# A change to a kernel

A Trainium2 kernel in raw Bass. Each change is traced through the code before it is run; then its result is given, and at the end why.

## The inputs

From the reference program:

~~~python
D_MODEL = 1024
BATCH = 1
SEQ = 256
DEPTH = 2
GRID_W = 64
CTX_LEN = 256
N_MIXERS = 4
EPS = 1e-6
ROPE_THETA = 10000.0
Q_BLOCK = 128
FNET_GROUPS = 8
FNET_GROUP_DIM = D_MODEL // FNET_GROUPS
DIFF_HEAD_DIM = 64
DIFF_HEADS = D_MODEL // (2 * DIFF_HEAD_DIM)
HGRN_EXPAND = 128
HGRN_HEADS = D_MODEL // HGRN_EXPAND
HGRN_HEAD_V = D_MODEL // HGRN_HEADS
HGRN_FORGET_DIM = HGRN_HEADS * HGRN_EXPAND
HGRN_CHUNK = 64
GQA_HEAD_DIM = 128
GQA_Q_HEADS = D_MODEL // GQA_HEAD_DIM
GQA_KV_HEADS = 2
GQA_GROUP = GQA_Q_HEADS // GQA_KV_HEADS
D_FF = -(-8 * D_MODEL // (3 * 256)) * 256
N_FNET_LAYERS = len(range(0, DEPTH, N_MIXERS))
N_DIFF_LAYERS = len(range(1, DEPTH, N_MIXERS))
N_HGRN_LAYERS = len(range(2, DEPTH, N_MIXERS))
N_GQA_LAYERS = len(range(3, DEPTH, N_MIXERS))
DEPTH_2 = 1
N_META = 16
MLA_HEADS = 8
MLA_NOPE = 128
MLA_ROPE = 64
MLA_V = 128
MLA_Q_RANK = 256
MLA_KV_RANK = 256
MLA_WIDTH = MLA_HEADS * MLA_V
ROPE_BASE = 10000.0
NA_HEADS = 16
NA_HEAD_DIM = 64
def setup_inputs(seed=0):
    out = dict(first_inputs(seed))
    for name, value in second_inputs(seed + 1).items():
        if name != "x":
            out[name + "_2"] = value
    return out
def setup_inputs(seed=0):
    import zlib
    import numpy as np
    out = dict(_drawn_inputs(seed))
    spreads = {}
    factors = {'fnet_b_out': 7.473,
     'diff_q_gain': 8.0,
     'diff_k_gain': 8.0,
     'diff_lambda': 2.975,
     'diff_subln_gain': 5.308,
     'norm_w_2': 5.962,
     'q_lat_norm_w_2': 8.0,
     'kv_lat_norm_w_2': 8.0,
     'mla_qn_w_2': 8.0,
     'mla_qpe_w_2': 8.0,
     'mla_kn_w_2': 8.0,
     'mla_kpe_w_2': 8.0,
     'na_q_norm_w_2': 8.0,
     'na_k_norm_w_2': 8.0,
     'na_meta_bias_2': 3.872}
    for name, (base, spread) in spreads.items():
        noise = np.random.default_rng([zlib.crc32(name.encode()), seed]).standard_normal(out[name].shape)
        drawn = base * np.exp(spread * noise) if base else spread * noise
        out[name] = jnp.asarray(drawn.astype(out[name].dtype))
    for name, factor in factors.items():
        out[name] = (out[name] * factor).astype(out[name].dtype)
    return out
~~~

## The kernel

This version passes the check below. Parts that the changes do not touch are left out, as marked.

~~~python
import math
from contextlib import ExitStack
import numpy as np
import concourse.bass as bass
from concourse import mybir
F32 = mybir.dt.float32
F32R = mybir.dt.float32r
ACT = mybir.ActivationFunctionType
ALU = mybir.AluOpType
AX_X = mybir.AxisListType.X
P = 128
D = 1024
KD = D // P
L = 256
LC = 256
NT = L + LC
GRID_W = 64
ROWS = L // GRID_W
# ... lines 19 to 24 left out
N_META = 16
L2 = L + N_META
MLA_HEADS, MLA_NOPE, MLA_ROPE, MLA_V, MLA_RANK = 8, 128, 64, 128, 256
NA_HEADS, NA_DIM, NA_WIN_R, NA_WIN_C = 16, 64, 8, 16
# ... lines 29 to 32 left out
AHEAD = SPLIT_SLOTS
SLAB = 2048
HALF = SLAB // 2
IN_QLAT, IN_KVLAT, IN_KPE, IN_GMLA = 0, 256, 512, 576
# ... lines 37 to 42 stand in the diff
    half = np.kron(np.eye(2), np.ones((64, 64)))
    rot = np.zeros((P, P))
    for m in range(P):
        if m % 64 < 32:
# ... lines 47 to 60 left out
    col = np.tile(np.arange(GRID_W, dtype=f32), ROWS)
    ang = np.concatenate([row[:, None] * inv, col[:, None] * inv], -1).astype(f32).T
    ang_d = np.tile(ang, (4, 1))
    inv = (f32(10000.0) ** (-(np.arange(0, MLA_ROPE, 2, dtype=f32) / f32(MLA_ROPE)))).astype(f32)
    pos = np.concatenate([np.arange(N_META, L2), np.arange(N_META)]).astype(f32)
# ... lines 66 to 71 left out
    return {
        "ident": eye, "ones": np.ones((P, P)), "half": half, "rot": rot,
        "cos_d": np.cos(ang_d), "sin_d": np.sin(ang_d), "cos_m": np.cos(ang_m), "sin_m": np.sin(ang_m),
        "mask": mask, "fold": (np.arange(P)[:, None] % 2 == np.arange(2)) & (np.arange(P)[:, None] < 4),
        "dft_g": dft_g, "cos_l": cos_l, "nsin_l": nsin_l,
    }
# ... lines 78 to 83 stand in the diff
PAR_ROWS = {"norm_gain": 4 * KD, "fnet_b": KD, "norm_w": KD, "q_lat": 2, "kv_lat": 2, "subln": 1, "dq": 1,
            "dk": 1, "qn": 1, "kn": 1, "qpe": 1, "kpe": 1, "naq": 1, "nak": 1, "lam_a": 1, "lam_b": 1,
            "c": KD, "c_ctx": KD}
PAR_AT = {}
for _name, _n in PAR_ROWS.items():
    PAR_AT[_name] = sum(PAR_ROWS[x] for x in list(PAR_ROWS)[:list(PAR_ROWS).index(_name)])
N_PAR = sum(PAR_ROWS.values())
N_ADA = 2 * 6 * KD
# ... lines 92 to 99 stand in the diff
        at += n
# ... lines 101 to 106 stand in the diff
        def sb(name, shape, dt=F32):
            return ctx.enter_context(nc.sbuf_tensor(name, shape, dt))
        def sem(name):
# ... lines 110 to 112 left out
        x_ctx = sb("x_ctx", [P, KD, LC])
        x_meta = sb("x_meta", [P, KD, N_META])
        HW = L2 + L
# ... lines 116 to 123 left out
        tab = sb("tab", [P, KEPT])
        ex = sb("ex", [P, 2, 2, 512])
# ... lines 126 to 128 left out
        t1 = sb("t1", [P, L2])
# ... lines 130 to 143 left out
        meta_b = sb("meta_b", [P, NA_HEADS * N_META])
        subg = sb("subg", [P, 1])
        T, at = {}, 0
        for name in list(TABLE_COLS)[:N_KEPT]:
            T[name] = tab[:, at:at + TABLE_COLS[name]]
            at += TABLE_COLS[name]
        def view(at, n, pattern=None, **kw):
            v = big[:, at:at + n]
            return v.rearrange(pattern, **kw) if pattern else v
        xin = view(0, 4096, "p (t d) -> p t d", t=4)
        h32 = view(4096, 4096, "p (k n) -> p k n", k=KD)
        uv = view(8192, 2048, "p (s t c) -> p s t c", s=2, t=4)
        dft_g = view(10240, 2 * P)
        cos_l = view(10240 + 2 * P, 2 * L, "p (t n) -> p t n", t=2)
        nsin_l = view(10240 + 2 * P + 2 * L, 2 * L, "p (t n) -> p t n", t=2)
        dq = view(0, 2048, "p (h n) -> p h n", h=8)
        dk = view(2048, 4096, "p (h n) -> p h n", h=8)
        dv = view(6144, 4096, "p (t e) -> p t e", t=4)
        qn = view(0, 2048, "p (h n) -> p h n", h=8)
        qp = view(2048, 2048, "p (h n) -> p h n", h=8)
        kn = view(4096, 8 * L2, "p (h n) -> p h n", h=8)
        kp = view(6272, L2)
        mv = view(6544, 3072, "p (t e) -> p t e", t=3)
        mg = view(9616, 2048, "p (h n) -> p h n", h=8)
# ... lines 168 to 178 stand in the diff
        s_rows = sem("rows_landed")
        s_tab = sem("tables_landed")
        s_xin = sem("x_landed")
# ... lines 182 to 184 left out
        used = sem("half_used")
        s_turn = sem("turned")
# ... lines 187 to 195 left out
        s_sq = sem("norm_squared")
# ... lines 197 to 213 left out
        s_as = sem("act_split")
# ... lines 215 to 220 left out
        s_ucp = sem("unit_copied")
# ... lines 222 to 245 left out
        def positive(eng, s, value):
            if type(value) is int and value <= 0:
                return
            eng.wait_ge(s, value)
        def raw_half(at):
            g, half = divmod(at, 2)
            v = raw[:, g % RAW_SLOTS, :]
            if G["ffn0_out"] <= g < G["ffn0_out"] + 11 or G["ffn1_out"] <= g < G["ffn1_out"] + 11 \
                    or g >= G["out2"]:
# ... lines 255 to 262 stand in the diff
            _, n, k = raw_half(at)
            v = which[:, at % SPLIT_SLOTS, 0:n]
            return v.rearrange("p (k n) -> p k n", k=k) if k > 1 else v
# ... lines 266 to 273 left out
        def load_slab(sp, g, at, src, k, n):
            positive(sp, split, 2 * (g - RAW_SLOTS + 1))
            sp.dma_start(raw[:, at % RAW_SLOTS, 0:k * n].rearrange("p (k n) -> p k n", k=k),
                         src.rearrange("(k p) n -> p k n", p=P)).then_inc(landed[at % RAW_SLOTS], 16)
# ... lines 278 to 291 left out
        def mod_parts(layer, n, ctx_too):
# ... lines 293 to 295 left out
            if ctx_too:
                parts.append((lambda k: x_ctx[:, k, :], L, LC, lambda k: gsc[:, layer, n, k, 1:2],
                              lambda k: ada[:, layer, sec * KD + k, 1:2]))
            return parts
        NORMS = {
# ... lines 301 to 311 left out
        BASE, SPLIT_BASE, at = {}, {}, 0
# ... lines 313 to 332 left out
        def norm_rstd(act, link, name):
            tiles, dim, parts, _, _ = NORMS[name]
# ... lines 335 to 341 left out
        def norm_round(act, name):
            tiles, _, parts, hi, _ = NORMS[name]
            for k in range(tiles):
                act.wait_ge(s_mul, BASE[name] + k + 1)
                at = 0
                for _, off, w, _, shift in parts:
                    ins = nc.scalar.activation(hi[:, k, off:off + w], nrm[:, k % 2, at:at + w], ACT.Identity,
                                               bias=shift(k) if shift else 0.0)
# ... lines 350 to 357 left out
        def norm_dve(dve, name):
            tiles, _, parts, hi, lo = NORMS[name]
            b, sb_ = BASE[name], SPLIT_BASE[name]
            dve.wait_ge(s_rstd, ORDER.index(name) + 1)
# ... lines 362 to 372 left out
            def shifted(k):
# ... lines 374 to 377 left out
                for _, off, w, _, shift in parts:
                    src = nrm[:, k % 2, at:at + w]
                    if hi is None:
                        ins = nc.vector.tensor_scalar(h32[:, k, off:off + w], src, shift(k), None, ALU.add)
                    else:
                        ins = nc.vector.scalar_tensor_tensor(
                            out=lo[:, k, off:off + w], in0=src, scalar=shift(k) if shift else 0.0,
# ... lines 385 to 392 left out
        def norm_sum(pe, name, k):
            tiles, _, parts, _, _ = NORMS[name]
            pe.wait_ge(s_sq, BASE[name] + k + 1)
            for bank, a, b in SUMS[name]:
                ins = nc.tensor.matmul(ps[:, bank, 0:b - a], T["ones"], sq[:, k % 2, a:b], start=(k == 0),
# ... lines 398 to 402 left out
        def unit(kind, q, k, col, cols, width, frees, **kw):
            return dict(kind=kind, q=q, k=k, col=col, cols=cols, w=width, frees=frees, **kw)
        def seg(dst, a, b):
            return (dst, a, b)
        DIFF_UNITS, LAT_UNITS, GATE_UNITS, MLA_UNITS, NA_UNITS = [], [], [], [], []
        for h in range(8):
            DIFF_UNITS.append(unit("head", 2 * G["diff_k"] + h, KD, 0, P, NT, 1,
                                   red="half", dim=64, gain="dk", rope=("cos_d", "sin_d", L),
                                   out=[seg(dk[:, h, L:NT], L, NT)], dst=dk[:, h, 0:L]))
        for h in range(8):
            DIFF_UNITS.append(unit("head", 2 * G["diff_q"] + h, KD, 0, P, L, 1,
                                   red="half", dim=64, gain="dq", rope=("cos_d", "sin_d", L), out=[],
                                   dst=dq[:, h, :]))
        for s in range(4):
# ... lines 417 to 446 stand in the diff
            NA_UNITS.append(unit("head", 2 * G["naq"] + m, KD, 0, P, L, 1, red="half",
                                 dim=64, gain="naq", rope=None, out=[seg(nq[:, m, :], 0, L)]))
        for m in range(8):
            NA_UNITS.append(unit("head", 2 * G["nak"] + m, KD, 0, P, L2, 1, red="half",
# ... lines 451 to 461 stand in the diff
        n_unit = n_head = n_rope = n_copy = n_mid = 0
        for phase in PHASES:
            for u in phase:
# ... lines 465 to 468 left out
                if u["kind"] == "head":
                    u["h"] = n_head
                    n_head += 1
                    if u["rope"]:
# ... lines 473 to 478 left out
        ROPED = [u for u in ALL_UNITS if u.get("rope")]
        def unit_out(u):
            bank = u["u"] % 3
            if u["kind"] == "token":
# ... lines 483 to 489 left out
        def unit_start(pe, u, first_of_half):
            if first_of_half:
                pe.wait_ge(split, u["q"] + 1)
            if u["u"] >= 3:
                v = ALL_UNITS[u["u"] - 3]
                if v["kind"] == "head":
                    pe.wait_ge(s_unrm, v["h"] + 1)
                else:
                    pe.wait_ge(s_ucp, v["c"] + 1)
        def unit_tile(u, k):
            mh, ml = (ah, al) if "src" in u else (hh, hl)
            off = u.get("src", 0)
            o = unit_out(u)
            q = u["q"]
            first, last = k == 0, k == u["k"] - 1
            if u["kind"] == "token":
                tok = slice(u["tok"], u["tok"] + u["w"])
                if u["col"] is None:
                    def cols(w):
                        return tile_of(w, q, 2, 512)[:, k, :].rearrange("p (h two e) -> p h two e", h=2,
                                                                        two=2)[:, :, 1, :]
                else:
                    def cols(w):
                        at = (q - 1) % SPLIT_SLOTS
                        return w[:, at:at + 2, k * P:(k + 1) * P]
                oo = o.rearrange("p (h e) -> p h e", h=2)
                nc.tensor.matmul(oo, mh[:, k, tok], cols(wh), start=first, stop=False)
                nc.tensor.matmul(oo, mh[:, k, tok], cols(wl), start=False, stop=False)
                ins = nc.tensor.matmul(oo, ml[:, k, tok], cols(wh), start=False, stop=last)
            elif q == 2 * G["kpe"] + 1:
                at = q - 1 + k // 4
                m = slice(off, off + u["w"])
# ... lines 522 to 528 stand in the diff
                ins = product(o, whv[:, k, c], wlv[:, k, c], mh[:, k, m], ml[:, k, m], first, last)
            if last:
                if u["frees"]:
                    ins.then_inc(used, u["frees"])
                else:
                    ins.then_inc(s_unit, 1)
        def units_pe(pe, phase, h_base=None, before=0):
            for i in range(len(phase) + 2):
                if i == 0 and h_base is not None:
                    for u in phase[:2]:
                        unit_start(pe, u, True)
                    for k in range(KD):
                        pe.wait_ge(s_h, h_base + k + 1)
                        for u in phase[:2]:
                            unit_tile(u, k)
                elif before <= i < len(phase) and (i > 1 or h_base is None):
                    unit_start(pe, phase[i], i == 0 or phase[i - 1]["q"] != phase[i]["q"])
                    for k in range(phase[i]["k"]):
                        unit_tile(phase[i], k)
                if 1 <= i <= len(phase) and phase[i - 1]["kind"] == "head":
                    u = phase[i - 1]
                    h, m = u["h"], u["cols"]
                    pe.wait_ge(s_usq, h + 1)
                    positive(pe, s_urs, h - 1)
                    nc.tensor.matmul(ps[0:m, 3 + h % 2, 0:u["w"]], T[u["red"]][0:m, 0:m],
                                     sq[0:m, h % 2, 0:u["w"]], start=True, stop=True).then_inc(s_usum, 1)
                if 2 <= i and phase[i - 2].get("rope"):
                    u = phase[i - 2]
                    m, w = u["cols"], u["rope"][2]
                    pe.wait_ge(s_unrm, u["h"] + 1)
                    positive(pe, s_urdy, u["r"] - 1)
                    nc.tensor.matmul(ps[0:m, 5 + u["r"] % 2, 0:w], T["rot"][0:m, 0:m],
                                     nrm[0:m, u["h"] % 2, 0:w], start=True, stop=True).then_inc(s_urot, 1)
        def units_act(act, link, phase):
            for i in range(len(phase) + 1):
                if i < len(phase):
                    u = phase[i]
                    unit_done(act, u)
                    if u["kind"] == "head":
# ... lines 568 to 570 left out
                    else:
                        f = ACT.Silu if u["kind"] == "silu" else ACT.Copy
                        nc.scalar.activation(u["dst"], unit_out(u), f).then_inc(s_ucp, 1)
                    if u["frees"]:
                        round_next(act, u["q"] + 1 - u["frees"], u["frees"])
                if i >= 1 and phase[i - 1]["kind"] == "head":
# ... lines 577 to 580 left out
                    link(nc.scalar.activation(rstd[0:m, 1, 0:w], ps[0:m, 3 + u["h"] % 2, 0:w], ACT.Ln,
                                              bias=eps_c[0:m, 0:1], scale=1.0 / u["dim"]))
                    nc.scalar.activation(rstd[0:m, 0, 0:w], rstd[0:m, 1, 0:w], ACT.Exp,
                                         scale=-0.5).then_inc(s_urs, 1)
        def units_dve(dve, link, phase):
            for i in range(len(phase) + 2):
# ... lines 587 to 605 left out
                if i >= 2 and phase[i - 2].get("rope"):
                    u = phase[i - 2]
                    m = u["cols"]
                    cos, sin, w = u["rope"]
# ... lines 610 to 616 left out
                    nc.vector.tensor_tensor(u["dst"], t1[0:m, 0:w], tile, ALU.add).then_inc(s_urdy, 1)
            done = [u for u in phase if u.get("rope")]
            if done:
                dve.wait_ge(s_urdy, done[-1]["r"] + 1)
        def chunk_plan(keys):
            return [(a, min(P, keys - a)) for a in range(0, keys, P)]
        ATT = {
            "diff": dict(heads=8, maps=2, keys=NT, scale=DIFF_DIM ** -0.5, pair=1),
            "mla": dict(heads=8, maps=1, keys=L2, scale=(MLA_NOPE + MLA_ROPE) ** -0.5, pair=1),
            "na": dict(heads=16, maps=1, keys=L2, scale=NA_DIM ** -0.5, pair=2),
        }
        step_base = head_base = group_base = map_base = 0
        for name, a in ATT.items():
            a.update(name=name, steps=2 * a["heads"], s0=step_base, h0=head_base, g0=group_base, m0=map_base)
            a["groups"] = a["heads"] // a["pair"]
# ... lines 632 to 635 left out
        def scores_of(a, h, t, c):
            q = slice(t * P, (t + 1) * P)
            if a["name"] == "diff":
                r = slice(64 * c, 64 * c + 64)
                return [(dq[r, h, q], dk[r, h, :])]
            if a["name"] == "mla":
                return [(qn[:, h, q], kn[:, h, :]), (qp[0:MLA_ROPE, h, q], kp[0:MLA_ROPE, :])]
            r = slice(64 * (h % 2), 64 * (h % 2) + 64)
            off = N_META if t == 0 else 0
            return [(nq[r, h // 2, q], nkx[r, h // 2, off:off + L2])]
        def chunks_of(a, t):
            if a["name"] == "na" and t == 1:
# ... lines 648 to 656 stand in the diff
            return ps[:, 6 + f % 2, 0:L]
        def att_pe(pe, a, tail=None):
            for i in range(a["steps"] + 6):
                if i < a["steps"]:
                    h, t = divmod(i, 2)
                    if i >= 2:
                        if a["name"] == "na":
# ... lines 664 to 666 left out
                    for c in range(a["maps"]):
                        pairs = scores_of(a, h, t, c)
                        for j, (w, m) in enumerate(pairs):
                            ins = nc.tensor.matmul(ps[:, score_bank(a, i, c), 0:a["keys"]], w, m,
                                                   start=(j == 0), stop=(j == len(pairs) - 1))
                    ins.then_inc(s_sc, 1)
                if i % 2 == 1 and 0 <= (i - 5) // 2 < a["heads"]:
                    h = (i - 5) // 2
                    f = h // a["pair"]
                    pe.wait_ge(s_trc, a["s0"] + 2 * h + 2)
                    if h % a["pair"] == 0:
                        positive(pe, s_on, a["g0"] + f - 1)
                    part = P // a["pair"]
                    row = h % a["pair"] * part
# ... lines 681 to 687 stand in the diff
                if 2 <= i < a["steps"] + 2:
                    j0 = i - 2
                    pe.wait_ge(s_w, a["s0"] + j0 + 1)
# ... lines 691 to 697 left out
        def sub_sum(pe, a, h):
            pe.wait_ge(s_osq, h + 1)
            nc.tensor.matmul(ps[:, 6 + h % 2, L:2 * L], T["ones"], sq[:, h % 2, 0:L], start=True,
                             stop=True).then_inc(s_osum, 1)
        def att_act(act, link, a):
            diff = a["name"] == "diff"
            for i in range(a["steps"] + 10):
                if i < a["steps"]:
                    for c in range(a["maps"]):
                        act.wait_ge(s_mx, a["s0"] + i + 1)
                        src = ex[:, i % 2, 1, 0:a["keys"]] if a["name"] == "na" else \
                            ps[:, score_bank(a, i, c), 0:a["keys"]]
                        positive(act, s_tr, a["s0"] + i - 1)
                        nc.scalar.activation(ex[:, i % 2, c, 0:a["keys"]], src, ACT.Exp,
                                             bias=nm[:, i % 2, c:c + 1],
                                             accum_out=sm[:, i % 2, c:c + 1]).then_inc(s_ex, 1)
                if 2 <= i < a["steps"] + 2:
                    j0 = i - 2
                    h, t = divmod(j0, 2)
                    act.wait_ge(s_tr, a["s0"] + j0 + 1)
                    if h >= 2:
# ... lines 719 to 728 stand in the diff
                if diff and i % 2 == 1 and 0 <= (i - 5) // 2 < a["heads"]:
                    h = (i - 5) // 2
                    act.wait_ge(s_pv, a["h0"] + h + 1)
                    positive(act, s_osum, h - 1)
                    nc.scalar.activation(sq[:, h % 2, 0:L], o_psum(a, h), ACT.Square).then_inc(s_osq, 1)
                if diff and i % 2 == 0 and 0 <= (i - 6) // 2 < a["heads"]:
# ... lines 735 to 737 left out
                    link(nc.scalar.activation(rstd[:, 1, 0:L], ps[:, 6 + h % 2, L:2 * L], ACT.Ln, bias=eps_c[:, 0:1],
# ... lines 739 to 741 left out
                f, rest = divmod(i - (8 if diff else 2 * a["pair"] + 4), 2 * a["pair"])
                if rest == 0 and 0 <= f < a["groups"]:
                    o_round(act, a, f)
        def o_out(a, f, which):
            return which[:, f, L2:L2 + L] if a["name"] == "mla" else which[:, f, 0:L]
# ... lines 747 to 753 left out
        def att_dve(dve, link, mark, a):
            diff, na = a["name"] == "diff", a["name"] == "na"
            n = a["keys"]
# ... lines 757 to 759 left out
            def weights(i, inverted):
                j = i % 2
                dve.wait_ge(v_ch, inverted)
                if diff:
# ... lines 764 to 774 left out
            for i in range(a["steps"] + 10):
                if i < a["steps"]:
                    dve.wait_ge(s_sc, a["s0"] + i + 1)
                    if na:
# ... lines 779 to 781 left out
                        nc.vector.tensor_tensor(ex[:, i % 2, 1, 0:n], ps[:, score_bank(a, i, 0), 0:n],
                                                bias[:, h % 2, off:off + n], ALU.add).then_inc(s_sb, 1)
# ... lines 784 to 806 left out
                else:
                    per = 2 * a["pair"]
                    f, rest = divmod(i - per - 3, per)
                    if rest == 0 and 0 <= f < a["groups"]:
                        dve.wait_ge(s_pv, a["h0"] + a["pair"] * (f + 1))
# ... lines 812 to 824 left out
        def outproj_pe(pe, halves, n, base, norm, first_wait, between=None, before=()):
# ... lines 826 to 850 left out
        def _(sp):
            def load(g, src, k, n):
                load_slab(sp, g, g, src, k, n)
            sp.dma_start(rows[0:N_PAR, P:2 * P], d["params"]).then_inc(s_rows, 16)
            sp.dma_start(tab[:, 0:FIRST], d["tables"][:, 0:FIRST]).then_inc(s_rows, 16)
            sp.dma_start(rows[0:N_ADA, 0:P], d["b_ada"]).then_inc(s_rows, 16)
            for s in range(24):
                if s == RAW_SLOTS:
# ... lines 859 to 861 left out
                    sp.dma_start(h32[0:N_META, 0:2, :].rearrange("p a b -> p (a b)"), d["meta_tokens_2"])\
                        .then_inc(s_xin, 16)
                load(G["ada0"] + s, d["w_ada"][0, :, s * 256:(s + 1) * 256], KD, 256)
            for m in range(0, KD, 2):
                load(FNET_OUT_Q[m] // 2, d["fnet_w_out"][0, :, m * P:(m + 2) * P], KD, 256)
                if m in (2, 4):
                    load(FNET_OUT_Q[m] // 2 + 1, d["w_ada"][1, :, (m - 2) * P:m * P], KD, 256)
            def ffn0_turn(i):
                g = G["ffn0_in"]
                for j, (w, lay, col) in enumerate(((d["ffn_w_in"], 0, i * 256), (d["w_ada"], 1, i * 512 + 512),
                                                   (d["ffn_w_in"], 0, i * 256 + D_FF),
                                                   (d["w_ada"], 1, i * 512 + 768))):
                    load_slab(sp, g + 4 * i + j, g + j, w[lay, :, bass.ds(col, 256)], KD, 256)
# ... lines 875 to 886 left out
            for g, col in ((G["diff_k"], D), (G["diff_q"], 0), (G["diff_v"], 2 * D)):
                for s in range(4):
                    load(g + s, d["diff_w_in"][0, :, col + s * 256:col + (s + 1) * 256], KD, 256)
            for s in range(4):
                load(G["diff_out"] + s, d["diff_w_out"][0, :, s * 256:(s + 1) * 256], KD, 256)
# ... lines 892 to 895 left out
            ffn1(0, 0, G["ffn1_in"])
            with sp.Fori(0, 5) as i:
                for t in range(2):
# ... lines 899 to 915 stand in the diff
                load(G["out2"] + s, d["w_out_2"][0, s * 256:(s + 1) * 256, :], 2, D)
            for t in range(2):
                sp.wait_ge(s_fo, t + 1)
# ... lines 919 to 922 left out
        def _(pool):
            pool.wait_ge(s_xin, 48)
            pool.dma_start(tab[:, FIRST:], d["tables"][:, FIRST:]).then_inc(s_tab, 16)
            pool.dma_start(big[:, 10240:10240 + FOURIER], d["fourier"]).then_inc(s_tab, 16)
            pool.dma_start(meta_b[:, :], d["meta_bias"].to_broadcast([P, NA_HEADS * N_META])
                           if False else bass.AP(tensor=d["meta_bias"].tensor, offset=0,
                                                 ap=[[0, P], [1, NA_HEADS * N_META]])).then_inc(s_metab, 16)
            pool.wait_ge(s_metab, 16)
            pool.wait_ge(s_tab, 32)
            pool.wait_ge(s_on, ATT["mla"]["g0"] + ATT["mla"]["groups"])
            flat = NA_HEADS * REL_R * REL_C
            for half in range(2):
                first = flat - 1 - (NA_HEADS - 1) * REL_R * REL_C - (NA_WIN_R - 1 - 2 - half) * REL_C \
                    - (NA_WIN_C - 1) - (RUN - 1)
                pool.dma_start(runs[64 * half:64 * half + 64, :, :],
                               bass.AP(tensor=d["rel_bias_rev"].tensor, offset=first,
                                       ap=[[1, 64], [REL_R * REL_C, NA_HEADS], [1, RUN]])).then_inc(s_runs, 16)
            pool.wait_ge(s_runs, 32)
            for h in range(NA_HEADS):
# ... lines 942 to 948 stand in the diff
                    nc.gpsimd.tensor_copy(bias[:, s, c:c + N_META], meta_b[:, h * N_META:(h + 1) * N_META])
                nc.gpsimd.tensor_tensor(
                    bias[:, s, N_META:N_META + SLOTS_R * GRID_W].rearrange("p (j c) -> p j c", j=SLOTS_R),
                    run, mask, ALU.add).then_inc(s_bias, 1)
        @block.scalar
        def _(act):
# ... lines 955 to 971 left out
            for k in range(KD):
                act.wait_ge(s_turn, 3 + k)
                nc.scalar.activation(x_ctx[:, k, :], ps[:, 2 + k % 2, 0:LC], ACT.Copy).then_inc(s_turn_a, 1)
# ... lines 975 to 1000 left out
            for m, q in enumerate(FNET_OUT_Q):
# ... lines 1002 to 1005 left out
                nc.scalar.activation(ex[:, m % 2, 0, :], ps[:, m % 4, :], ACT.Identity, scale=1.0,
                                     bias=par_of("fnet_b", m)).then_inc(s_opa, 1)
# ... lines 1008 to 1018 left out
            def act_round(layer, k, at, n, q0):
                if type(k) is not int or k >= 2:
# ... lines 1021 to 1047 left out
                for k in range(2):
                    act_round(layer, k, k, n, q0)
            def ffn0_turn(i, at):
                for j in range(8):
# ... lines 1052 to 1058 stand in the diff
                ffn0_turn(i, q)
            ffn0_turn(10, q + 80)
            ffn_out(0, G["ffn0_out"], NT, "diff")
            units_act(act, link, DIFF_UNITS)
            att_act(act, link, ATT["diff"])
# ... lines 1064 to 1072 left out
            def ffn1_turn(i, at):
                first = i * 4 + q1
                for j in range(4):
# ... lines 1076 to 1082 stand in the diff
                for t in range(2):
                    ffn1_turn(2 * i + 1 + t, q1 + 4 + 4 * t)
            for t in (9, 10):
# ... lines 1086 to 1091 stand in the diff
            units_act(act, link, MLA_UNITS)
            att_act(act, link, ATT["mla"])
            units_act(act, link, NA_UNITS)
            exp_and_ln()
            att_act(act, link, ATT["na"])
            round_next(act, 2 * G["out2"], 16)
# ... lines 1098 to 1102 left out
        def _(dve):
# ... lines 1104 to 1118 left out
            for gain, scale in (("dq", ATT["diff"]["scale"]), ("qn", ATT["mla"]["scale"]),
                                ("qpe", ATT["mla"]["scale"]), ("naq", ATT["na"]["scale"])):
                link(nc.vector.tensor_scalar(par_of(gain), par_of(gain), scale, None, ALU.mult))
# ... lines 1122 to 1187 left out
            for m, q in enumerate(FNET_OUT_Q):
# ... lines 1189 to 1191 left out
                add_gated(ex[:, m % 2, 0, :], 0, 2, m, LC, L, x_ctx, 1).then_inc(s_x, 1)
# ... lines 1193 to 1202 left out
            def act_split(layer, k, at, n, q0):
                dve.wait_ge(s_ar, k + (layer * KF + 1))
                nc.vector.tensor_tensor(al[:, at % 2, 0:n], big[:, bass.ds(k * n, n)],
                                        ah[:, at % 2, 0:n].bitcast(F32), ALU.subtract).then_inc(s_as, 1)
            def ffn_out(layer, g0, n):
# ... lines 1208 to 1213 left out
                for k in range(2):
                    act_split(layer, k + 2, k, n, q0)
                    split_next(dve, q0 + k)
                with dve.Fori(0, 2) as i:
                    for j in range(8):
                        act_split(layer, i * 8 + (j + 4), j, n, q0)
                        split_low(dve, i * 8 + (q0 + 2 + j + AHEAD), q0 + 2 + j + AHEAD)
                for k in range(18, 20):
                    act_split(layer, k + 2, k, n, q0)
                    split_next(dve, q0 + k)
                for m in range(KD):
# ... lines 1225 to 1229 left out
                    if layer == 0:
                        ins = add_gated(ps[:, m, :], layer, 5, m, LC, L, x_ctx, 1)
# ... lines 1232 to 1235 left out
            def ffn0_turn(i, at):
                for j in range(8):
                    split_low(dve, i * 8 + (q + j + AHEAD), at + j + AHEAD)
                    if j in (4, 5):
# ... lines 1240 to 1246 stand in the diff
            ffn0_turn(0, q)
            with dve.Fori(1, 10) as i:
                ffn0_turn(i, q)
# ... lines 1250 to 1252 left out
            norm_dve(dve, "diff")
            units_dve(dve, link, DIFF_UNITS)
            att_dve(dve, link, mark, ATT["diff"])
# ... lines 1256 to 1263 left out
            def ffn1_turn(i, at):
                first = i * 4 + q1
                for j in range(4):
# ... lines 1267 to 1275 stand in the diff
                    ffn1_turn(2 * i + 1 + t, q1 + 4 + 4 * t)
            for t in (9, 10):
                ffn1_turn(t, q1 + 4 * t)
            ffn_out(1, G["ffn1_out"], L)
            dve.wait_ge(s_x, X_FFN1 + KD)
            norm_dve(dve, "second")
            units_dve(dve, link, LAT_UNITS)
            norm_dve(dve, "lat")
            units_dve(dve, link, GATE_UNITS)
            units_dve(dve, link, MLA_UNITS)
            att_dve(dve, link, mark, ATT["mla"])
            units_dve(dve, link, NA_UNITS)
            att_dve(dve, link, mark, ATT["na"])
            split_next(dve, 2 * G["out2"], 16)
# ... lines 1290 to 1294 left out
        def _(pe):
# ... lines 1296 to 1300 left out
            for c in range(2):
                ins = nc.tensor.matmul(ps[:, 3 - 2 * c, c:c + 1], T["ones"][64 * c:64 * c + 64, :],
                                       sml[64 * c:64 * c + 64, 0:1], start=True, stop=True)
            ins.then_inc(s_turn, 1)
            def ada_slab(at, half, q):
                pe.wait_ge(split, q + 2)
                for k in range(KD):
                    for w in (wh, wl):
                        ins = nc.tensor.matmul(
                            ps[0:4, 6, half * 256:(half + 1) * 256].rearrange("p (h e) -> p h e", h=2),
                            condr[:, k, :], w[:, at % SPLIT_SLOTS:at % SPLIT_SLOTS + 2, k * P:(k + 1) * P],
                            start=(k == 0 and w is wh), stop=(k == KD - 1 and w is wl))
# ... lines 1313 to 1447 left out
            def ffn0_turn(i, h_base=None):
# ... lines 1449 to 1451 left out
                if h_base is None:
# ... lines 1453 to 1460 left out
            ffn_out(0, G["ffn0_out"], NT, "diff")
            pe.wait_ge(s_x, X_FFN0 + KD)
            units_pe(pe, DIFF_UNITS, BASE["diff"])
            pe.wait_ge(s_urdy, 16)
            pe.wait_ge(s_ucp, 16)
            steps = ATT["diff"]["steps"]
# ... lines 1467 to 1469 left out
            def diff_tail(i):
                if i in (steps + 1, steps + 3):
                    pe.wait_ge(s_ex, ATT["diff"]["maps"] * steps)
                    for m in range(i - steps - 1, i - steps + 1):
                        outproj_part(pe, diff_out[m], m, range(5), L, head_split)
            att_pe(pe, ATT["diff"], diff_tail)
            outproj_pe(pe, diff_out, L, X_DIFF, "ffn1", head_split,
                       before=[(m, k) for m in range(4) for k in range(5)])
# ... lines 1478 to 1485 left out
            with pe.Fori(0, 5) as i:
                for t in range(2):
                    ffn1_turn(2 * i + 1 + t, q1 + 4 + 4 * t)
# ... lines 1489 to 1501 stand in the diff
                    pe.wait_ge(s_ex, a["m0"] + a["steps"])
                    u = NA_UNITS[i - a["steps"]]
                    unit_start(pe, u, True)
                    for k in range(KD):
                        unit_tile(u, k)
            att_pe(pe, ATT["mla"], mla_tail)
            units_pe(pe, NA_UNITS, before=3)
            pe.wait_ge(s_unrm, max(u["h"] for u in NA_UNITS if u["kind"] == "head") + 1)
            pe.wait_ge(s_ucp, NA_UNITS[-1]["c"] + 1)
            def out_half(k):
                q = 2 * G["out2"] + k
# ... lines 1513 to 1521 left out
                for t in range(2):
                    at = (L2 + t * P) if k < 8 else t * P
# ... lines 1524 to 1534 left out
            def na_tail(i):
                if i == ATT["na"]["steps"] + 1:
                    pe.wait_ge(s_ex, map_base)
                    out_half(0)
            att_pe(pe, ATT["na"], na_tail)
# ... lines 1540 to 1575 left out
~~~

## The check

Each version is built for the chip and then run in the instruction-level simulator with its race detector on. The run must end, and the outputs must be finite and agree with the reference within bounds. A version can fail by a data race, a semaphore race, a deadlock, NaN or inf, wrong values, a read of memory that it has not written, or a refusal by the build. The simulator fills memory that was never written with NaN and refuses most reads of bytes that still belong to an earlier tile. The race detector takes semaphore waits and drains, with what follows from them, as order. Queue order serves between TensorE's matmuls and transposes, except in the row-tile case below; on another engine it does not order a compute instruction's write after an earlier compute instruction's read, whatever the distance. It also counts as data races, when nothing orders them, two engines on one PSUM bank and 32-partition quadrant, reads included; two matmuls from different row tiles of one tiling mode into one bank and quadrant; and two Pool instructions in which different Q7 cores both read or both write the same 16 partitions, the cores being counted from each operand's start partition. A wait on an engine's compute instruction covers its earlier compute instructions. Most reads of SBUF or PSUM bytes last written under another tensor's name are refused, padding included.

## Change 1, to the kernel above

~~~diff
--- before.py
+++ after.py
@@ -37,6 +37,7 @@
 IN_NAQ, IN_NAK, IN_NAV, IN_GNA = 1600, 2624, 3648, 4672
 SLOTS_R = 2 * ROWS - 2
 RUN = REL_C * (SLOTS_R - 1) + GRID_W
+RUNS_AT = 6400
 BIAS_W = N_META + SLOTS_R * GRID_W + N_META
 def shape_tables():
     eye = np.eye(P)
@@ -78,6 +79,7 @@
 TABLE_COLS = {"ident": P, "ones": P, "fold": 2, "half": P, "rot": P, "cos_d": L, "sin_d": L, "cos_m": L2, "sin_m": L2,
               "mask": GRID_W, "dft_g": 2 * P, "cos_l": 2 * L, "nsin_l": 2 * L}
 N_KEPT = 10
+ROTARY_AT = sum(list(TABLE_COLS.values())[:list(TABLE_COLS).index("cos_d")])
 FIRST = 2 * P + 2
 KEPT = sum(list(TABLE_COLS.values())[:N_KEPT])
 FOURIER = 2 * P + 4 * L
@@ -92,8 +94,8 @@
 def slab_starts():
     stages = [("ada0", 24), ("fnet_out", 6), ("ffn0_in", 44), ("ffn0_out", 11),
               ("diff_k", 4), ("diff_q", 4), ("diff_v", 4), ("diff_out", 4), ("ffn1_in", 22), ("ffn1_out", 11),
-              ("lat", 2), ("kpe", 1), ("gmla", 4), ("uq", 2), ("ukv", 2),
-              ("naq", 4), ("nak", 4), ("nav", 4), ("gna", 4), ("out2", 8)]
+              ("kpe", 1), ("lat", 2), ("gmla", 4), ("mix", 8),
+              ("naq", 4), ("nak", 4), ("gna", 4), ("out2", 8)]
     at, out = 0, {}
     for name, n in stages:
         out[name] = at
@@ -101,6 +103,9 @@
     out["end"] = at
     return out
 G = slab_starts()
+NAV_G = [G["mix"] + 2 * s for s in range(4)]
+UQ_G = [G["mix"] + 1, G["mix"] + 3]
+UKV_G = [G["mix"] + 5, G["mix"] + 7]
 FNET_OUT_Q = [2 * G["fnet_out"] + m + 2 * (m >= 4) + 2 * (m >= 6) for m in range(KD)]
 def build(nc, d, out):
     with ExitStack() as ctx:
@@ -168,11 +173,20 @@
         lat32 = ex[:].rearrange("p a b c -> p (a b c)")[:, 0:2 * HW].rearrange("p (k n) -> p k n", k=2)
         nq = view(0, 2048, "p (h n) -> p h n", h=8)
         nkx = view(2048, 8 * (L2 + N_META), "p (h n) -> p h n", h=8)
-        nv = view(4352, 3072, "p (t e) -> p t e", t=3)
-        ng = view(7424, 2048, "p (h n) -> p h n", h=8)
-        runs = view(9472, NA_HEADS * RUN, "p (h n) -> p h n", h=NA_HEADS)
-        bias = view(12976, 2 * BIAS_W, "p (s n) -> p s n", s=2)
-        wT = x_ctx[:].rearrange("p k n -> p (k n)").rearrange("p (s c n) -> p s c n", s=2, c=4)
+        ng = view(4352, 2048, "p (h n) -> p h n", h=8)
+        runs = view(RUNS_AT, NA_HEADS * RUN, "p (h n) -> p h n", h=NA_HEADS)
+        bias = view(RUNS_AT + NA_HEADS * RUN, 2 * BIAS_W, "p (s n) -> p s n", s=2)
+        nv_real = view(11664, 2048, "p (t e) -> p t e", t=2)
+        assert RUNS_AT + NA_HEADS * RUN + 2 * BIAS_W <= 11664
+        x_ctx_flat = x_ctx[:].rearrange("p k n -> p (k n)")
+        wT = x_ctx_flat.rearrange("p (s c n) -> p s c n", s=2, c=4)
+        wT3 = x_ctx_flat[:, 0:6 * L].rearrange("p (s c n) -> p s c n", s=2, c=3)
+        def nv_of(t, at, n):
+            if t < 2:
+                return nv_real[:, t, at:at + n]
+            if at < 512:
+                return tab[0:N_META, ROTARY_AT + at:ROTARY_AT + at + n]
+            return x_ctx_flat[0:N_META, 6 * L + at - 512:6 * L + at - 512 + n]
         def par_of(name, k=0, n=1):
             at = N_ADA + PAR_AT[name] + k
             return par[:, at:at + n]
@@ -255,8 +269,7 @@
                 return v[:, half * D:(half + 1) * D], D, 1
             if g == G["kpe"]:
                 return v[:, half * 256:(half + 1) * 256], 256, 1
-            k, n = {G["uq"]: (2, 768), G["uq"] + 1: (2, 768), G["ukv"]: (2, 1024),
-                    G["ukv"] + 1: (2, 1024)}.get(g, (KD, 256))
+            k, n = (2, 768) if g in UQ_G else (2, 1024) if g in UKV_G else (KD, 256)
             v = v[:, 0:k * n].rearrange("p (k n) -> p k n", k=k)[:, :, half * n // 2:(half + 1) * n // 2]
             return v, k * n // 2, k
         def split_half(which, at):
@@ -417,30 +430,41 @@
             for t in range(4):
                 DIFF_UNITS.append(unit("token", 2 * (G["diff_v"] + s) + 1, KD, 0, 256, P, 2 * (t == 3), tok=t * P,
                                        dst=dv[:, t, s * 256:(s + 1) * 256]))
+        LAT_UNITS.append(unit("head", 2 * G["kpe"] + 1, KD, 0, MLA_ROPE, L2, 2, red="ones", dim=64,
+                              gain="kpe", rope=("cos_m", "sin_m", L2), out=[], dst=kp[0:MLA_ROPE, :]))
         for m in range(2):
             LAT_UNITS.append(unit("copy", 2 * G["lat"] + m, KD, 0, P, L, 1, dst=lat32[:, m, 0:L]))
         for m in range(2):
             LAT_UNITS.append(unit("copy", 2 * G["lat"] + 2 + m, KD, 0, P, L2, 1, dst=lat32[:, m, L:HW]))
-        LAT_UNITS.append(unit("head", 2 * G["kpe"] + 1, KD, 0, MLA_ROPE, L2, 2, red="ones", dim=64,
-                              gain="kpe", rope=("cos_m", "sin_m", L2), out=[], dst=kp[0:MLA_ROPE, :]))
         hd = MLA_NOPE + MLA_ROPE
-        for h in range(8):
-            q = 2 * G["uq"] + h // 2
-            MLA_UNITS.append(unit("head", q, 2, h % 2 * hd, P, L, 0, red="ones",
-                                  dim=128, gain="qn", rope=None, out=[seg(qn[:, h, :], 0, L)], src=0))
-            MLA_UNITS.append(unit("head", q, 2, h % 2 * hd + P, MLA_ROPE, L, h % 2,
-                                  red="ones", dim=64, gain="qpe", rope=("cos_m", "sin_m", L), out=[],
-                                  dst=qp[0:MLA_ROPE, h, :], src=0))
-        for h2 in range(4):
-            q = 2 * G["ukv"] + h2
-            for j in range(2):
-                h = 2 * h2 + j
-                MLA_UNITS.append(unit("head", q, 2, j * 256, P, L2, 0, red="ones",
-                                      dim=128, gain="kn", rope=None, out=[seg(kn[:, h, :], 0, L2)], src=L))
-            for t in range(3):
-                MLA_UNITS.append(unit("token", q, 2, None, 256, P if t < 2 else N_META,
-                                      int(t == 2), tok=L + t * P, src=L,
-                                      dst=mv[0:(P if t < 2 else N_META), t, h2 * 256:(h2 + 1) * 256]))
+        def query_units(h):
+            q = 2 * UQ_G[h // 4] + h // 2 % 2
+            return [unit("head", q, 2, h % 2 * hd, P, L, 0, red="ones", dim=128, gain="qn", rope=None,
+                         out=[seg(qn[:, h, :], 0, L)], src=0),
+                    unit("head", q, 2, h % 2 * hd + P, MLA_ROPE, L, h % 2, red="ones", dim=64, gain="qpe",
+                         rope=("cos_m", "sin_m", L), out=[], dst=qp[0:MLA_ROPE, h, :], src=0)]
+        def key_value_units(h2):
+            q = 2 * UKV_G[h2 // 2] + h2 % 2
+            keys = [unit("head", q, 2, j * 256, P, L2, 0, red="ones", dim=128, gain="kn", rope=None,
+                         out=[seg(kn[:, 2 * h2 + j, :], 0, L2)], src=L) for j in range(2)]
+            values = [unit("token", q, 2, None, 256, P if t < 2 else N_META, int(t == 2), tok=L + t * P, src=L,
+                           dst=mv[0:(P if t < 2 else N_META), t, h2 * 256:(h2 + 1) * 256]) for t in range(3)]
+            return keys + values
+        def na_value_units(s):
+            return [unit("token", 2 * NAV_G[s] + 1, KD, 0, 256, P if t < 2 else N_META, 2 * (t == 2), tok=t * P,
+                         dst=nv_of(t, s * 256, 256)) for t in range(3)]
+        na_v = [na_value_units(s) for s in range(4)]
+        MLA_UNITS.append(na_v[0][0])
+        for s in range(4):
+            second, third = na_v[s][1:]
+            ahead = [na_v[s + 1][0]] if s < 3 else []
+            if s < 2:
+                a = query_units(4 * s) + query_units(4 * s + 1)
+                b = query_units(4 * s + 2) + query_units(4 * s + 3)
+                MLA_UNITS += a[:1] + [second] + a[1:3] + [third] + a[3:] + b[:3] + ahead + b[3:]
+            else:
+                a, b = key_value_units(2 * s - 4), key_value_units(2 * s - 3)
+                MLA_UNITS += a[:1] + [second] + a[1:2] + [third] + a[2:] + b[:3] + ahead + b[3:]
         for m in range(8):
             GATE_UNITS.append(unit("silu", 2 * G["gmla"] + m, KD, 0, P, L, 1, dst=mg[:, m, :]))
         for m in range(8):
@@ -451,11 +475,6 @@
                                  dim=64, gain="nak", rope=None,
                                  out=[seg(nkx[:, m, 0:N_META], L, L2),
                                       seg(nkx[:, m, N_META:N_META + L2], 0, L2)]))
-        for s in range(4):
-            for t in range(3):
-                NA_UNITS.append(unit("token", 2 * (G["nav"] + s) + 1, KD, 0, 256, P if t < 2 else N_META,
-                                     2 * (t == 2), tok=t * P,
-                                     dst=nv[0:(P if t < 2 else N_META), t, s * 256:(s + 1) * 256]))
         for m in range(8):
             NA_UNITS.append(unit("silu", 2 * G["gna"] + m, KD, 0, P, L, 1, dst=ng[:, m, :]))
         PHASES = [DIFF_UNITS, LAT_UNITS, GATE_UNITS, MLA_UNITS, NA_UNITS]
@@ -522,7 +541,7 @@
                 ins = product(o, tile_of(wh, at, 4, MLA_ROPE)[:, k % 4, :],
                               tile_of(wl, at, 4, MLA_ROPE)[:, k % 4, :], mh[:, k, m], ml[:, k, m], first, last)
             else:
-                n = P if u["k"] == KD else (384 if q < 2 * G["ukv"] else 512)
+                n = P if u["k"] == KD else (384 if q // 2 in UQ_G else 512)
                 whv, wlv = tile_of(wh, q, u["k"], n), tile_of(wl, q, u["k"], n)
                 c = slice(u["col"], u["col"] + u["cols"])
                 m = slice(off, off + u["w"])
@@ -648,9 +667,12 @@
                 return [(N_META, P), (N_META + P, P), (0, N_META)]
             return chunk_plan(a["keys"])
         def values_of(a, h, j, n):
-            v = {"diff": dv, "mla": mv, "na": nv}[a["name"]]
-            w = P // a["pair"]
-            return v[0:n, j, h * w:(h + 1) * w]
+            if a["name"] == "na":
+                return nv_of(j, h * NA_DIM, NA_DIM)
+            v = dv if a["name"] == "diff" else mv
+            return v[0:n, j, h * P:(h + 1) * P]
+        def turned(a):
+            return wT if a["name"] == "diff" else wT3
         def score_bank(a, i, c):
             return (i % 2) * a["maps"] + c
         def o_psum(a, f):
@@ -681,7 +703,7 @@
                     plan = chunk_plan(a["keys"])
                     for j, (_, n) in enumerate(plan):
                         ins = nc.tensor.matmul(o_psum(a, f)[row:row + part, :], values_of(a, h, j, n),
-                                               wT[0:n, h % 2, j, :], start=(j == 0), stop=(j == len(plan) - 1))
+                                               turned(a)[0:n, h % 2, j, :], start=(j == 0), stop=(j == len(plan) - 1))
                     ins.then_inc(s_pv, 1)
                 if a["name"] == "diff" and i % 2 == 0 and 0 <= (i - 6) // 2 < a["heads"]:
                     sub_sum(pe, a, (i - 6) // 2)
@@ -719,10 +741,10 @@
                         act.wait_ge(s_pv, a["h0"] + h - 1)
                     full = [c for c in chunk_plan(a["keys"]) if c[1] == P]
                     ins = nc.scalar.activation(
-                        wT[:, h % 2, 0:len(full), t * P:(t + 1) * P],
+                        turned(a)[:, h % 2, 0:len(full), t * P:(t + 1) * P],
                         ps[:, 4 + j0 % 2, 0:len(full) * P].rearrange("p (c n) -> p c n", c=len(full)), ACT.Copy)
                     if len(full) < len(chunk_plan(a["keys"])):
-                        ins = nc.scalar.activation(wT[0:N_META, h % 2, len(full), t * P:(t + 1) * P],
+                        ins = nc.scalar.activation(turned(a)[0:N_META, h % 2, len(full), t * P:(t + 1) * P],
                                                    ps[0:N_META, 4 + j0 % 2, len(full) * P:(len(full) + 1) * P],
                                                    ACT.Copy)
                     ins.then_inc(s_trc, 1)
@@ -899,17 +921,18 @@
                     ffn1(i, 2 * i + 1 + t, G["ffn1_in"] + 2 + 2 * t)
             ffn_out_all(1, G["ffn1_out"])
             w_in = d["w_in_2"]
+            load(G["kpe"], w_in[0, :, IN_KPE:IN_KPE + MLA_ROPE], KD, MLA_ROPE)
             load(G["lat"], w_in[0, :, IN_QLAT:IN_QLAT + 256], KD, 256)
             load(G["lat"] + 1, w_in[0, :, IN_KVLAT:IN_KVLAT + 256], KD, 256)
-            load(G["kpe"], w_in[0, :, IN_KPE:IN_KPE + MLA_ROPE], KD, MLA_ROPE)
             for s in range(4):
                 load(G["gmla"] + s, w_in[0, :, IN_GMLA + s * 256:IN_GMLA + (s + 1) * 256], KD, 256)
-            for s in range(2):
-                load(G["uq"] + s, d["w_uq_2"][0, :, s * 768:(s + 1) * 768], 2, 768)
-            for s in range(2):
-                load(G["ukv"] + s, d["w_ukv_2"][0, :, s * 1024:(s + 1) * 1024], 2, 1024)
-            for g, col in ((G["naq"], IN_NAQ), (G["nak"], IN_NAK), (G["nav"], IN_NAV),
-                           (G["gna"], IN_GNA)):
+            for s in range(4):
+                load(NAV_G[s], w_in[0, :, IN_NAV + s * 256:IN_NAV + (s + 1) * 256], KD, 256)
+                if s < 2:
+                    load(UQ_G[s], d["w_uq_2"][0, :, s * 768:(s + 1) * 768], 2, 768)
+                else:
+                    load(UKV_G[s - 2], d["w_ukv_2"][0, :, (s - 2) * 1024:(s - 1) * 1024], 2, 1024)
+            for g, col in ((G["naq"], IN_NAQ), (G["nak"], IN_NAK), (G["gna"], IN_GNA)):
                 for s in range(4):
                     load(g + s, w_in[0, :, col + s * 256:col + (s + 1) * 256], KD, 256)
             for s in range(8):
@@ -942,7 +965,7 @@
                 s = h % 2
                 if h >= 2:
                     pool.wait_ge(s_sb, 2 * (h - 1))
-                at = 9472 + (NA_HEADS - 1 - h) * RUN + RUN - 1
+                at = RUNS_AT + (NA_HEADS - 1 - h) * RUN + RUN - 1
                 run = bass.AP(tensor=big, offset=at, ap=[[13824, P], [-REL_C, SLOTS_R], [-1, GRID_W]])
                 mask = bass.AP(tensor=tab, offset=sum(list(TABLE_COLS.values())[:N_KEPT - 1]), ap=[[KEPT, P], [0, SLOTS_R], [1, GRID_W]])
                 for c in (0, N_META + SLOTS_R * GRID_W):
@@ -1052,7 +1075,7 @@
                     round_half(act, i * 8 + (q + j + AHEAD), at + j + AHEAD)
                     if j < 2:
                         silu_gate(i, j, NT, 0, i * 8 + (q + j))
-                    if j == 5 and type(i) is int and i == 10:
+                    if j == 4 and type(i) is int and i == 10:
                         first_rounds(0, NT, 2 * G["ffn0_out"])
             ffn0_turn(0, q)
             with act.Fori(1, 10) as i:
@@ -1076,7 +1099,7 @@
                     round_half(act, first + (j + AHEAD), at + j + AHEAD)
                     if j < 2:
                         silu_gate(i, j, L, KF, first + j)
-                    if j == 2 and type(i) is int and i == 10:
+                    if j == 1 and type(i) is int and i == 10:
                         first_rounds(1, L, 2 * G["ffn1_out"])
             ffn1_turn(0, q1)
             with act.Fori(0, 4) as i:
@@ -1086,6 +1109,7 @@
                 ffn1_turn(t, q1 + 4 * t)
             ffn_out(1, G["ffn1_out"], L, "second")
             units_act(act, link, LAT_UNITS)
+            act.wait_ge(s_ucp, LAT_UNITS[-1]["c"] + 1)
             norm_act(act, link, "lat")
             units_act(act, link, GATE_UNITS)
             exp_and_ln()
@@ -1240,7 +1264,7 @@
                         up_times_gate(i, j - 4, NT, 0, i * 8 + (q + j))
                     if j == 3 and (type(i) is not int or i >= 1):
                         ada_bias(i + 12)
-                    if j == 6 and type(i) is int and i == 10:
+                    if j == 5 and type(i) is int and i == 10:
                         for k in range(2):
                             act_split(0, k, k, NT, 0)
                 ada_copy(i + 13, i * 8 + (q + 7))
@@ -1267,9 +1291,9 @@
                     split_low(dve, first + (j + AHEAD), at + j + AHEAD)
                     if j >= 2:
                         up_times_gate(i, j - 2, L, KF, first + j)
-                if type(i) is int and i == 10:
-                    for k in range(2):
-                        act_split(1, k, k, L, 0)
+                    if j == 2 and type(i) is int and i == 10:
+                        for k in range(2):
+                            act_split(1, k, k, L, 0)
             ffn1_turn(0, q1)
             with dve.Fori(0, 4) as i:
                 for t in range(2):
@@ -1489,13 +1513,16 @@
             ffn_out(1, G["ffn1_out"], L, "second")
             pe.wait_ge(s_x, X_FFN1 + KD)
             units_pe(pe, LAT_UNITS, BASE["second"])
+            unit_start(pe, GATE_UNITS[0], True)
+            for k in range(KD):
+                unit_tile(GATE_UNITS[0], k)
             norm_pe(pe, "lat")
-            units_pe(pe, GATE_UNITS)
+            units_pe(pe, GATE_UNITS, before=1)
             pe.wait_ge(s_h, BASE["lat"] + 2)
             units_pe(pe, MLA_UNITS)
             pe.wait_ge(s_urdy, ROPED[-1]["r"] + 1)
             pe.wait_ge(s_unrm, max(u["h"] for u in MLA_UNITS if u["kind"] == "head") + 1)
-            pe.wait_ge(s_ucp, MLA_UNITS[-1]["c"] + 1)
+            pe.wait_ge(s_ucp, max(u["c"] for u in MLA_UNITS if "c" in u) + 1)
             def mla_tail(i):
                 a = ATT["mla"]
                 if a["steps"] <= i < a["steps"] + 3:
~~~

### Trace

1. Hunks in order.
- RUNS_AT = 6400 and ROTARY_AT name new offsets in `big` and `tab`.
- The slab list is reordered: kpe before lat, and uq, ukv, nav merged into `mix`. NAV_G, UQ_G, UKV_G index it.
- `nv` moves to `big` 11664 plus 16-partition pieces of `tab` and `x_ctx`. `ng`, `runs`, `bias` move. `wT3` is a three-chunk `wT`.
- raw_half and unit_tile choose widths by the new lists.
- LAT_UNITS starts with kpe. MLA_UNITS interleaves NA value units. NA_UNITS loses them.
- values_of and `turned(a)` select the new views in att_pe and att_act.
- SP loads follow the new order. Pool's `at` uses RUNS_AT.
- first_rounds and act_split move one half earlier in both FFNs.
- Activation gains a wait on s_ucp before the lat norm. PE runs GATE_UNITS[0] before `norm_pe(pe, "lat")` and waits on the maximum `c`.

2. Slab numbers. Old tail: 2+1+4+2+2+4+4+4+4+8 = 35. New: 1+2+4+8+4+4+4+8 = 35. SP loads kpe, lat, lat+1, four gmla, then mix+0 (nav), mix+1 (uq), mix+2, mix+3, mix+4, mix+5 (ukv), mix+6, mix+7. These match NAV_G, UQ_G = mix+1, mix+3 and UKV_G = mix+5, mix+7, in increasing g. The widths 2×768 and 2×1024 match raw_half, and 384 or 512 matches unit_tile.

3. Do frees stay in half order? For s=0 the order is na0[0], qn0, na0[1], qpe0, qn1, na0[2] (frees 2: halves 2mix, 2mix+1), qpe1 (frees 2mix+2), qn2, qpe2, qn3, na1[0], qpe3 (frees 2mix+3). For s=1, na1[2] frees 2mix+4 and 2mix+5. For s=2: key, na2[1], key, na2[2] (frees 2), values whose last frees one, key, key, value, na3[0], value, value (frees one). s=3 is alike with no unit ahead. The order is monotone, so `round_next(act, u["q"] + 1 - u["frees"], u["frees"])` visits consecutive halves.

4. Can na1[0] starve? It needs split ≥ 2mix+6, while 2mix+3 is still held and halves through 2mix+2 are freed. Half 2mix+5 reuses the slot of 2mix+5−SPLIT_SLOTS. SPLIT_SLOTS is on an omitted line. With 4 slots that is 2mix+1, freed by na0[2] earlier on PE; Activation and DVE handle it at that earlier unit. The window is at most three live halves, so no cycle appears with four or more.

5. Engine lags. PE unit i waits for unit u−3; the head sum lags by one and the rotation by two. Take na1[0]: its predecessor qn2 is handled in earlier Activation and DVE iterations. Roped heads still alternate with qn heads, so head parity of `sq` and `nrm` is as before, with tokens only widening distances. The printed `dve.wait_ge(s_urdy, done[-1]["r"] + 1)` still ends the phase. The inner DVE waits are omitted.

6. New value bytes. nv_real is 11664..13712, within the 13824 row. MLA views end at 9616+2048 = 11664. bias ends at 6400+3504+832 = 10736. Fourier data ended at 10240+1280 = 11520 and FFN products at 22×512 = 11264, so none of these touch it.

7. The meta rows. ROTARY_AT = 128+128+2+128+128 = 514, and cos_d with sin_d is 512 wide: exactly s=0,1. DIFF_UNITS alone read cos_d; DVE finished them before diff attention, and Activation's waits through diff attention follow. cos_m begins at 1026, untouched. For s=2,3 the columns are 1536..2047 of x_ctx, and wT3 ends at 2×3×256 = 1536. Diff's `wT` used that range, but `act.wait_ge(s_pv, a["h0"] + h + 1)` for every diff head orders PE's reads ahead of the new writes. A head h<8 gives at<512, so values_of picks the same pieces as the writers. Both tensors are used under their own names, fp32, from partition 0.

8. runs and bias now cover kp's tail, mv and part of mg. Pool first waits `s_on` for all mla groups; DVE's group work waits `s_pv` of the group's heads, so the PE reads of mv and the earlier score reads of kp are over. The gate read of mg lies in omitted lines; the same s_on wait already guarded the old runs over mg. ng 4352..6400 covers kn and 128 columns of kp; Activation writes it after its unit's PE completion, and PE issued those gna matmuls after the mla work. TensorE completes matmuls in program order, as the Trainium skill's page "TensorE: Matmul & The Clock Gate" states.

9. LAT with kpe first. PE runs kpe and the first lat copy together at i=0, needing halves 2kpe..2kpe+2, then the kpe sum at i=1 and rotation at i=2. kp at 6272 is past ffn1's 22×256 = 5632. Its rstd is reused by the lat norm: unit 35 waits s_unrm of unit 32 (kpe), and Activation waits for unit 35, so DVE's read is over. sq is covered by Activation's need for the kpe sum. The lat norm on Activation reads lat32 that Activation wrote; the new `act.wait_ge(s_ucp, LAT_UNITS[-1]["c"] + 1)` covers that, and the last unit is now a copy that owns a `c`.

10. GATE_UNITS[0] before the lat norm. DIFF has 32 units, LAT 5, so its u is 37, bank 1. It waits for unit 34's copy. Could norm_pe's sums overwrite bank 1 before Activation's Silu? SUMS is omitted. Before the change GATE units 37..39 entered banks 1, 2, 0 behind waits for older units only, with the lat sums possibly unread, which suggests sums lie elsewhere, though norm_pe's own waits are unseen. This stays open without a fault shown. Its weights need LAT's frees only, not the norm, so there is no cycle. `before=1` then skips only i=0.

11. MLA uses hh for nav units (no `src`), and o_out of mla writes hh columns L2 onward, after these reads. `norm "lat"` is waited by `s_h` before MLA_UNITS. The PE waits on the maximum `c`, NA_UNITS[-1] is silu with a `c`, so the values have landed before PV. NA_UNITS[0] has u = 45+48 = 93, bank 0, as formerly 81.

12. FFN shifts. Activation at i=10, j=4 rounds products 0 and 1, made in turn 0; silu at j<2 has passed either way. DVE's act_split at j=5 waits s_ar that Activation gives at j=4. In ffn1, rounds at j=1 and splits at j=2: DVE's split_low for j=2 needs Activation's j=2, which follows its first rounds. Neither needs the later DVE step.

13. Weighing: no printed line yields a certain failure. The riskiest new accesses are the meta rows in `tab` and `x_ctx`, closed by the 1536 bound and the s_pv waits, and GATE_UNITS[0] in bank 1, resting partly on omitted SUMS. The forecast is that it passes.

Verdict before the run: it passes the check (chance of passing: 78 in 100).

### Result

The version passed the check.

## Why change 1 passed

A near version failed with a data race:

~~~text
RaceCondition: Single-core race (core 0)
READ(ex) without proper synchronization with prior op WRITE(ex) which is Activation instruction #688, but this READ is only synchronized with Activation instructions through #685.
Prior Instruction I-2185 : ACT Activation wait:S[half_used]>=273 out=[dt.float32@ex_set+256:[[2048, 128], [1, 272]]] in=[dt.float32@ps_set+1024:[[4096, 128], [1, 272]], 0, 1, 0] func=ActivationFunctionType.Copy  update:S[unit_copied]++1
Current Instruction I-2195 : ACT Activation out=[dt.float32@sq_set+256:[[1056, 128], [1, 272]]] in=[dt.float32@ex_set+256:[[2048, 128], [1, 272]], 0, 1, 0] func=ActivationFunctionType.Square  update:S[norm_squared]++1
~~~

From that version to this one:

~~~diff
--- before.py
+++ after.py
@@ -1110,4 +1110,5 @@
             ffn_out(1, G["ffn1_out"], L, "second")
             units_act(act, link, LAT_UNITS)
+            act.wait_ge(s_ucp, LAT_UNITS[-1]["c"] + 1)
             norm_act(act, link, "lat")
             units_act(act, link, GATE_UNITS)
~~~

The place that broke in the near version is Activation's change from LAT_UNITS to the lat norm. The copies write `lat32`, a view of `ex`, and the norm squares it on the same engine.

Earlier the kpe head came last. Its later steps on Activation, such as `link(nc.scalar.activation(rstd[0:m, 1, 0:w]`, followed all four copies; likely their waits ordered the copies before the norm (the body of `link` and the head's other waits are left out). With kpe first, `units_act` reaches that `link` at i=1, and copies are issued at i=2, 3 and 4 after it.

The near version lacks only `act.wait_ge(s_ucp, LAT_UNITS[-1]["c"] + 1)`. Its message names a Copy into `ex_set+256`, 272 wide, which is `lat32[:, 0, L:HW]` (third copy), and the Square that reads it; order reached only #685, and the Copy is #688.

The rule comes from the check: waits and drains give order, and queue order serves between TensorE's matmuls and transposes, except in the row-tile case, not between these two Activation instructions. The last unit is now a copy with its own `c`, and `s_ucp` is raised by the Copy itself, so the wait covers all four. A pass in the simulator does not settle the chip.

The trace in hindsight. Step 9 decided it: it says the new wait "covers that, and the last unit is now a copy that owns a `c`", which is the line whose removal raced. It did not say that moving kpe first is what took the old order away, and step 13 named other accesses as the riskiest.

Step 4 rested on the unprinted `SPLIT_SLOTS`, step 5 on omitted DVE waits, step 8 on the omitted gate read of `mg`, and step 10 on the unprinted `SUMS`. The pass settles these for the simulator: no deadlock, and no race reported on bank 1 or on `mg`.

To carry over. When units of a phase are reordered so that a different kind comes last, check whether the next reader on the same engine relied on waits inside the unit formerly last, and that a wait that covers the new last writer (on its own semaphore or on a later compute instruction of that engine), or an explicit drain, stands before it.
